# A change to a kernel

A Trainium2 kernel in raw Bass. Each change is traced through the code before it is run; then its result is given, and at the end why.

## The inputs

From the reference program:

~~~python
D_MODEL = 1024
BATCH = 1
SEQ = 256
DEPTH = 1
DEC_BATCH = 8
DEC_SEQ = 8
PAST_LEN = 2048
PAGE_SIZE = 128
HEAD_DIM = 64
MIX_WIDTH = D_MODEL
CONV_CH = MIX_WIDTH // 4
CONV_K = 31
NSA_HEADS = MIX_WIDTH // 2 // HEAD_DIM
NSA_KV_HEADS = max(1, NSA_HEADS // 4)
GQA_GROUP = NSA_HEADS // NSA_KV_HEADS
CMP_BLOCK = 64
SEL_BLOCK = 64
N_SEL = 16
WINDOW = 512
Q_BLOCK = 64
FORCE_SCORE = 1e4
RET_HEADS = MIX_WIDTH // 4 // HEAD_DIM
RET_CHUNK = 128
N_EXPERTS = 32
TOP_K = 4
D_FF = D_MODEL
SWIGLU_LIMIT = 7.0
SWIGLU_ALPHA = 1.702
MOE_BLOCK = 128
PLE_DIM = 256
DEEPNORM_ALPHA = (2 * DEPTH) ** 0.25
DEEPNORM_BETA = (8 * DEPTH) ** -0.25
LN_EPS = 1e-5
NEG_INF = -1e30
TINY = 1e-30
COL_CONV = 2 * CONV_CH
COL_Q = NSA_HEADS * HEAD_DIM
COL_KV = 6 * NSA_KV_HEADS * HEAD_DIM
COL_GATE = 3 * NSA_HEADS
COL_RET = 4 * RET_HEADS * HEAD_DIM
IN_COLS = COL_CONV + COL_Q + COL_KV + COL_GATE + COL_RET
kernel_name = 'hybrid_conv_nsa_retention_moe_decoder_step'
~~~

The reference program's inputs, by name, type and shape:

~~~text
x_prompt: float32 [1, 256, 1024]
x_sample: float32 [8, 8, 1024]
p_prompt: float32 [1, 1, 256, 256]
p_sample: float32 [1, 8, 8, 256]
cache_nsa_kv: float32 [1, 160, 128, 4, 2, 64]
cache_win_kv: float32 [1, 8, 512, 2, 2, 64]
state_ret: float32 [1, 8, 4, 64, 64]
state_conv: float32 [1, 8, 30, 256]
page_table: int32 [8, 16]
w_in: float32 [1, 1024, 2840]
w_out: float32 [1, 1024, 1024]
conv_w: float32 [1, 31, 256]
conv_b: float32 [1, 256]
conv_ln_g: float32 [1, 256]
conv_ln_b: float32 [1, 256]
ret_norm_g: float32 [1, 256]
ln1_g: float32 [1, 1024]
ln1_b: float32 [1, 1024]
w_router: float32 [1, 1024, 32]
b_router: float32 [1, 32]
w_up: float32 [1, 32, 1024, 2048]
b_up: float32 [1, 32, 2048]
w_down: float32 [1, 32, 1024, 1024]
b_down: float32 [1, 32, 1024]
w_ple: float32 [1, 256, 1024]
w_plg: float32 [1, 1024, 1024]
ln2_g: float32 [1, 1024]
ln2_b: float32 [1, 1024]
~~~

## The kernel

This version passes the check below. Parts that the changes do not touch are left out, as marked.

~~~python
import math
F = 4
D, NPR, NB, TS = 1024, 256, 8, 8
NSM = NB * TS
NT = NPR + NSM
KT = D // 128
HD, HEADS, KV, GQ = 64, 8, 2, 4
PAST, PAGE = 2048, 128
NPG = PAST // PAGE
WIN = 512
RH, CC, CK = 4, 256, 31
NE, TOPK, FF, PLE = 32, 4, 1024, 256
CAP = 128
ROUNDS = -(-NT // CAP)
ENTRY = 16
HALF = CAP // 2
ALPHA = 2 ** 0.25
EPS, TINY, NEG = 1e-5, 1e-30, -1e30
LIMIT, SALPHA = 7.0, 1.702
MT = [128, 128, 64]
TQ, TCK, TSK, TWK, TRQ, TRK, TA, TG, TCV, TSV, TWV, TGATE, TRV, TRG = 0, 4, 5, 6, 7, 9, 11, 13, 15, 16, 17, 18, 19, 21
NTILE = 23
def const_layout():
# ... lines 24 to 28 left out
    for group in (sizes, late):
        at = 0
# ... lines 31 to 35 left out
def constants():
# ... lines 37 to 57 left out
    ds = q[None, :] - q[:, None]
# ... lines 59 to 126 left out
def build(nc, A, O):
# ... lines 128 to 132 left out
    MUL, ADD, SUB, MAXOP = ALU.mult, ALU.add, ALU.subtract, ALU.max
    JOB = jobs()
    LAY, NCONST, NLATE, LATE = const_layout()
    TE, VE, SE, GE = nc.tensor, nc.vector, nc.scalar, nc.gpsimd
    ctx = ExitStack()
    with ctx:
        def sem(name):
            return ctx.enter_context(nc.semaphore(name))
        def many(name, n):
            return [sem(f"{name}{k}") for k in range(n)]
        SLOT = 2048
        YCOLS = 2 * D + 3 * 128
        SIZE = 52960 - 8 * SLOT - YCOLS
        with nc.sbuf_tensor("early", [128, 8 * SLOT], f32) as early_part, nc.sbuf_tensor("early_rows", [128, YCOLS], f32) as early_rows:
            pass
        w_hi = ctx.enter_context(nc.sbuf_tensor("w_hi", [128, 3, SLOT], f32r))
        w_lo = ctx.enter_context(nc.sbuf_tensor("w_lo", [128, 3, SLOT], f32r))
        x_split = ctx.enter_context(nc.sbuf_tensor("x_split", [128, 4, 8 * CAP], f32r))
        y_part = ctx.enter_context(nc.sbuf_tensor("y_part", [128, YCOLS], f32))
        arena = ctx.enter_context(nc.sbuf_tensor("arena", [128, SIZE], f32))
        page_ids = ctx.enter_context(nc.sbuf_tensor("page_ids", [1, NB * NPG], i32))
# ... lines 154 to 156 left out
        h_dram = nc.dram_tensor("h_dram", [NT, D], f32).ap()
        slot_dram = nc.dram_tensor("slot_dram", [CAP * ROUNDS * NE, ENTRY], i32).ap()
        y_dram = nc.dram_tensor("y_dram", [NT * TOPK, D], f32).ap()
        conv_w = ctx.enter_context(nc.sbuf_tensor("conv_w", [128, 2, CK + 1], f32))
        psum = ctx.enter_context(nc.psum_tensor("psum", [128, 8, 512], f32))
# ... lines 162 to 167 left out
        class Cut:
            def __init__(self, at, end, of=None):
                self.at, self.end, self.of = at, end, arena if of is None else of
            def take(self, *dims):
                a = self.of[:, self.at:self.at + math.prod(dims)]
                self.at += math.prod(dims)
                assert self.at <= self.end, (dims, self.at, self.end)
                return split(a, dims)
# ... lines 176 to 185 left out
        w_out = Cut(0, U0).take(KT, D)
        w_plg = Cut(0, 4 * SLOT, early_part).take(KT, D)
        w_ple = Cut(4 * SLOT, 5 * SLOT, early_part).take(2, D)
# ... lines 189 to 197 left out
        ident, ones = const("ident"), const("ones")
# ... lines 199 to 209 left out
        assert xc.at <= X0 + 3072 + 4096
        xc.at = X0 + 3072 + 4096
# ... lines 212 to 224 left out
        mx, nmx, sums, fac = sm.take(4), sm.take(4), sm.take(4), sm.take(4)
# ... lines 226 to 236 left out
        assert ru.at <= C0 - NPR and su.at <= C0 - NPR
        acc = Cut(U0, C0).take(3, D)
        h = Cut(U0 + 3 * D, C0).take(3, D)
        ln = Cut(R0, M0).take(2, D)
        ec = Cut(X0, SIZE)
        wr, br, pT = ec.take(KT, NE), ec.take(NE), ec.take(2, NT)
        bup = ec.take(NE, 16)
        NI = ROUNDS * NE
        Mk, G = ec.take(3, NE), ec.take(3, NE)
        lg, top8, idxf, neg_top = ec.take(NE), ec.take(3, 8), ec.take(3, TOPK), ec.take(3)
        g4, gsum = ec.take(3, TOPK), ec.take(3)
# ... lines 248 to 254 stand in the diff
        gg, uu = ec.take(8, CAP), ec.take(8, CAP)
        onehot, weighted = split(gg.rearrange("p a b -> p (a b)")[:, 0:3 * TOPK * NE], (3, TOPK, NE)), \
            split(uu.rearrange("p a b -> p (a b)")[:, 0:3 * TOPK * NE], (3, TOPK, NE))
        act_sb = Cut(U0 + 6 * D, C0).take(8, CAP)
        xg = ec.take(D)
        slots = ec.take(NI, ENTRY).bitcast(i32)
        entries = ec.take(3, TOPK, ENTRY).bitcast(i32)
        chunk_in = [arena[:, k * SLOT:(k + 1) * SLOT] for k in range(4)] + [arena[:, R0:R0 + SLOT], arena[:, M0:M0 + SLOT]]
        assert SLOT <= KT * NT and SLOT == 2 * D
        many_i = page_ids
# ... lines 265 to 271 stand in the diff
        const_in, late_in, x_in, ids_in = sem("const_in"), sem("late_in"), sem("x_in"), sem("ids_in")
        w_in_here, cmp_here, sel_here = many("w_in_here", 4), many("cmp_here", 2), many("sel_here", NB)
        batch_means = sem("batch_means")
        conv_in, vec_in, wout_in, plg_in, ple_in = sem("conv_in"), sem("vec_in"), sem("wout_in"), sem("plg_in"), sem("ple_in")
        sin_in, xrow_in, ln1_in, ln2_in, moe_in = sem("sin_in"), sem("xrow_in"), sem("ln1_in"), sem("ln2_in"), sem("moe_in")
        vnew_in = sem("vnew_in")
        conv_e, conv_ready = sem("conv_e"), sem("conv_ready")
        gsig_ready, qbd_ready = sem("gsig_ready"), sem("qbd_ready")
        means_ready, cmp_max, cmp_exp, pcm_ready = sem("means_ready"), sem("cmp_max"), sem("cmp_exp"), sem("pcm_ready")
        pgc_ready = sem("pgc_ready")
        s_max, s_exp, s_fac, s_scaled = sem("s_max"), sem("s_exp"), sem("s_fac"), sem("s_scaled")
        pmean_ready, pc_max, pc_exp, pc_ready = sem("pmean_ready"), sem("pc_max"), sem("pc_exp"), sem("pc_ready")
        p_max, p_exp, p_fac, p_scaled = sem("p_max"), sem("p_exp"), sem("p_fac"), sem("p_scaled")
        kd_ready, qd_ready, rets_ready = sem("kd_ready"), sem("qd_ready"), sem("rets_ready")
        ret_e, ret_done, convn_in, conv_sig, mix_ready = sem("ret_e"), sem("ret_done"), sem("convn_in"), sem("conv_sig"), sem("mix_ready")
        states_ready = sem("states_ready")
        h_ready, top_ready, top_exp, sig_e = sem("h_ready"), sem("top_ready"), sem("top_exp"), sem("sig_e")
        mask_ready, G_ready, items_ready, rank_ready = sem("mask_ready"), sem("G_ready"), sem("items_ready"), sem("rank_ready")
        w_here, hi_ready, lo_ready, chunk_used = many("w_here", 6), sem("hi_ready"), sem("lo_ready"), sem("chunk_used")
        act_hi_ready, act_lo_ready = sem("act_hi_ready"), sem("act_lo_ready")
# ... lines 292 to 298 stand in the diff
        rows_out, states_out, wincopy_out, conv_out = sem("rows_out"), sem("states_out"), sem("wincopy_out"), sem("conv_out")
        dve_step, act_step, pool_step, dve_loop, dve_tail = sem("dve_step"), sem("act_step"), sem("pool_step"), sem("dve_loop"), sem("dve_tail")
        def bank(job):
            return JOB[job] % 8
        def ps(job):
            return psum[:, bank(job), :]
        def full(eng, job):
            eng.wait_ge(bank_full[bank(job)], JOB[job] // 8 + 1)
        def freed(eng, job):
# ... lines 308 to 313 left out
            def seen(ins):
                n[0] += 1
                ins.then_inc(s, 1)
                eng.wait_ge(s, start + n[0])
            seen.count = n
            return seen
        PER = 12
# ... lines 321 to 323 left out
        def page_loader(eng):
            regs = [eng.alloc_register(f"page{n}") for n in range(4)]
            def page_loads(b, dst, part, here):
                with eng.Fori(0, NPG // 4) as k:
                    eng.load(regs, page_ids[0:1, bass.ds(k * 4 + b * NPG, 4)])
                    pages = [eng.snap(reg, min_val=0, max_val=A["pages"].shape[0] - 1) for reg in regs]
                    for n, page in enumerate(pages):
                        eng.dma_start(dst[:, bass.ds(k * 1024 + n * 256, 256)],
                                      A["pages"][bass.ds(page, 1), :, part * 256:part * 256 + 256].rearrange("a p n -> (a p) n"))\
                            .then_inc(here, 16)
# ... lines 334 to 339 left out
        def _(sp):
# ... lines 341 to 374 left out
            sp.wait_ge(rows_out, 16 * 13)
# ... lines 376 to 386 left out
            def weights_to(e, c, buf):
                if c < 8:
                    dst, src = chunk_in[buf], up[e, c] if isinstance(e, int) else up[bass.ds(e, 1), c].rearrange("e p n -> (e p) n")
                else:
                    dst = chunk_in[buf].rearrange("p (a n) -> p a n", a=2)
                    src = down[e, c - 8] if isinstance(e, int) else down[bass.ds(e, 1), c - 8].rearrange("e p a n -> (e p) a n")
# ... lines 393 to 404 left out
            def next_weights(s, e, c, buf):
                sp.wait_ge(lo_ready, s + 1)
# ... lines 407 to 437 left out
            sp.wait_ge(hu_turned, n_items * 2)
            sp.dma_start(ln2, A["ln"][:, 2:4]).then_inc(ln2_in, 16)
            sp.wait_ge(y_sent, n_items * 16 + 16)
# ... lines 441 to 446 left out
        def _(pe):
            def mm(out, lhsT, rhs, start, stop):
                return TE.matmul(out, lhsT, rhs, start=start, stop=stop, skip_group_check=True)
# ... lines 450 to 482 left out
            half = [slice(b2 * 64, b2 * 64 + 64) for b2 in range(2)]
# ... lines 484 to 516 left out
            def sample_output(p, b2):
                job, cols, b = ("o", p), half[b2], 2 * p + b2
# ... lines 519 to 628 left out
            for c in range(3):
# ... lines 630 to 653 left out
                if c < 2:
# ... lines 655 to 657 left out
                    for hh in range(RH):
                        last = mm(ps(job)[head(hh), (hh // 2) * 64:(hh // 2) * 64 + 64], kd[:, hh * 64:hh * 64 + 64],
# ... lines 660 to 668 left out
            for z in range(2):
                job = ("ri", z)
                open_bank(pe, job)
                for hh in (z, z + 2):
                    for b in range(NB):
                        last = mm(ps(job)[0:64, hh * 64:hh * 64 + 64], q_wide[head(hh), hh // 2, b],
                                  s_in[head(hh), hh // 2, b], b == 0, b == NB - 1)
                close(last, job)
            for hp in range(2):
                job = ("rS_s", hp)
                open_bank(pe, job)
                for hh in (2 * hp, 2 * hp + 1):
                    last = mm(ps(job)[head(hh), :], kd[0:64, hh * 64:hh * 64 + 64], v_wide[0:64, hh], True, True)
# ... lines 682 to 696 left out
            for m in range(3):
                freed(pe, ("mx", m))
                for c in range(2):
                    job = ("wo", m, c)
                    open_bank(pe, job)
                    for k in range(KT):
                        last = mm(ps(job)[0:MT[m], :], mixT[:, k, tok(m)], w_out[:, k, c * 512:c * 512 + 512], k == 0, k == KT - 1)
# ... lines 704 to 714 left out
            for m in range(3):
# ... lines 716 to 719 left out
                for k in range(KT):
                    last = mm(ps(job)[0:MT[m], 0:NE], hT[:, k, tok(m)], wr[:, k], k == 0, k == KT - 1)
# ... lines 722 to 724 left out
            def gated_embedding(m):
                for c in range(2):
                    for what, w, x, K in (("plg", w_plg, hT, KT), ("ple", w_ple, pT, 2)):
                        job = (what, m, c)
                        open_bank(pe, job)
                        for k in range(K):
                            last = mm(ps(job)[0:MT[m], :], x[:, k, tok(m)], w[:, k, c * 512:c * 512 + 512], k == 0, k == K - 1)
# ... lines 732 to 734 left out
            for m in range(3):
                job = ("rank", m)
                open_bank(pe, job)
                for j in range(m + 1):
                    w = const("lower") if j == m else ones
                    last = mm(ps(job)[0:MT[m], 0:NE], w[0:MT[j], 0:MT[m]], Mk[0:MT[j], j], j == 0, j == m)
# ... lines 741 to 743 left out
            for j in range(3):
                last = mm(ps(job)[:, 0:NE], ones[0:MT[j], :], Mk[0:MT[j], j], j == 0, j == 2)
# ... lines 746 to 755 left out
            for m in range(3):
                for c in range(2):
                    job = ("bd", m, c)
                    open_bank(pe, job)
                    close(mm(ps(job)[0:MT[m], :], GTs[0:NE, tok(m)], bdn[0:NE, c * 512:c * 512 + 512], True, True), job)
            for job in list(JOB)[-8:]:
                freed(pe, job)
            def turn_x(i):
                pe.wait_ge(xg_here, i * 16 + 16)
# ... lines 765 to 786 stand in the diff
                def product(passes):
                    for k in range(KT):
                        pe.wait_ge(hi_ready, s + (k + 1))
                        for n_pass, (x, w) in enumerate(passes):
                            if w is w_lo:
                                pe.wait_ge(lo_ready, s + (k + 1))
                            for n in range(4):
                                final = k == KT - 1 and n_pass == len(passes) - 1
                                last = mm(psum[0:CAP, n, :], x[:, k], w[:, k_at(k), n * 512:n * 512 + 512], k == 0 and n_pass == 0, final)
                                if final and n < 3:
                                    last.then_inc(up_done, 1)
                        last.then_inc(chunk_used, 1)
                first = 0 if isinstance(s, int) and s % (NE * PER) == 0 else 8
                def k_at(k):
                    return (first + k) % 3
                with pe.If(many_slots > 0):
# ... lines 803 to 825 stand in the diff
                    pe.wait_ge(turned_read, i * 2 + 2)
# ... lines 827 to 833 stand in the diff
                up_product(i0, i0 * PER, is_many(i0))
                turn_x(i0 + 1)
                item(i0, r == 0, 1)
                with pe.Fori(1, NE - 2) as e:
# ... lines 838 to 843 stand in the diff
            for r in range(1, ROUNDS):
                with pe.If(n_items > r * NE):
                    stream(r)
        @block.scalar
        def _(act):
            seen = steps(act, act_step)
            def root(n, v):
                act.wait_ge(var_ready, n + 1)
                SE.activation(v, v, ACT.Sqrt).then_inc(std_ready, 1)
            def take(job, *pairs):
                full(act, job)
                for dst, src in pairs:
                    last = SE.activation(dst, src, ACT.Copy)
                last.then_inc(bank_free[bank(job)], 1)
# ... lines 858 to 866 left out
            for j in range(NTILE):
                full(act, ("proj", j))
                scale = 0.125 if j in (TQ, TQ + 1, TQ + 2, TQ + 3, TRK, TRK + 1) else 1.0
                SE.activation(uT[:, j], ps(("proj", j))[:, 0:NT], ACT.Copy, scale=scale).then_inc(bank_free[bank(("proj", j))], 1)
# ... lines 871 to 874 left out
            SE.activation(uT[:, TG:TG + 2], uT[:, TG:TG + 2], ACT.Sigmoid).then_inc(conv_e, 1)
            for m in range(3):
# ... lines 877 to 881 left out
                SE.activation(gsig[0:M, m], gateR[0:M, m], ACT.Sigmoid).then_inc(gsig_ready, 1)
# ... lines 883 to 888 left out
            def exp_s(p, n):
                a, b = ((0, 576), (576, 2688))[n]
                act.wait_ge(s_max, 2 * p + n + 1)
                SE.activation(S[:, a:b], S[:, a:b], ACT.Exp, bias=nmx[:, n + 1:n + 2],
                              accum_out=sums[:, n + 1:n + 2]).then_inc(s_exp, 1)
            def scale_s(p, n):
                a, b = ((0, 576), (576, 2688))[n]
                act.wait_ge(s_fac, 2 * p + n + 1)
                SE.activation(S[:, a:b], S[:, a:b], ACT.Copy, scale=fac[:, n + 1:n + 2]).then_inc(s_scaled, 1)
            for p in range(4):
                exp_s(p, 0)
                act.wait_ge(cmp_max, p + 1)
                SE.activation(st, st, ACT.Exp, bias=nmx[:, 0:1], accum_out=sums[:, 0:1]).then_inc(cmp_exp, 1)
# ... lines 902 to 912 left out
            SE.activation(pcs, pcs, ACT.Exp).then_inc(pc_exp, 1)
            def soften(m):
                Kq = 128 * (m // 8 + 1)
                for b2 in range(2):
                    act.wait_ge(p_max, 2 * m + b2 + 1)
                    SE.activation(Sp[:, m % 4, b2, 0:Kq], Sp[:, m % 4, b2, 0:Kq], ACT.Exp, bias=nmxp[:, m % 4, b2:b2 + 1],
                                  accum_out=sump[:, m % 4, b2:b2 + 1]).then_inc(p_exp, 1)
            def scale_p(m):
                act.wait_ge(p_fac, m + 1)
                Kq = 128 * (m // 8 + 1)
                for b2 in range(2):
                    last = SE.activation(Sp[:, m % 4, b2, 0:Kq], Sp[:, m % 4, b2, 0:Kq], ACT.Copy, scale=facp[:, m % 4, b2:b2 + 1])
# ... lines 925 to 939 left out
            SE.activation(sig[:, 0:2], rgR[:, 0:2], ACT.Sigmoid).then_inc(ret_e, 1)
            SE.activation(sig[0:64, 2], rgR[0:64, 2], ACT.Sigmoid).then_inc(ret_e, 1)
# ... lines 942 to 945 left out
            for m in range(3):
# ... lines 947 to 949 left out
                SE.activation(sig[0:M, m], convR[0:M, m], ACT.Sigmoid).then_inc(conv_sig, 1)
            for m in range(3):
                root(6 + m, rstd2[0:MT[m]])
            for m in range(3):
                M = MT[m]
                act.wait_ge(top_ready, m + 1)
                SE.activation(g4[0:M, m], top8[0:M, m, 0:4], ACT.Exp, bias=neg_top[0:M, m:m + 1], accum_out=gsum[0:M, m:m + 1]).then_inc(top_exp, 1)
            for m in range(3):
                M = MT[m]
                for c in range(2):
# ... lines 960 to 963 left out
                    SE.activation(sg[0:M, 0:512], ps(job)[0:M], ACT.Sigmoid).then_inc(bank_free[bank(job)], 1)
            def high(s, at, buf):
                act.wait_ge(w_here[buf], s // 6 * 16 + 16)
                act.wait_ge(chunk_used, s + 1)
                SE.activation(w_hi[:, at], chunk_in[buf], ACT.Copy).then_inc(hi_ready, 1)
            act.wait_ge(states_out, 32)
            act.wait_ge(rows_out, 16 * 13)
            full(act, ("ple", 2, 1))
            def rows_copy(i):
                act.wait_ge(x_turned, i + 1)
                SE.activation(x_hi.rearrange("p (a k) n -> p a (k n)", a=2), psum[:, 6:8, :], ACT.Copy).then_inc(xhi_ready, 1)
            def hidden_copy(i, used):
                for n in range(4):
                    if n < 3:
                        act.wait_ge(up_done, i * 3 + (n + 1))
# ... lines 979 to 994 stand in the diff
                def part(t):
                    act.wait_ge(w_here[(8 + t) % 6], i * 32 + ((8 + t) // 6 * 16 + 16))
                    act.wait_ge(chunk_used, s + (t + 1))
                    SE.activation(w_hi[:, (8 + t) % 3], chunk_in[(8 + t) % 6], ACT.Copy).then_inc(hi_ready, 1)
# ... lines 999 to 1015 stand in the diff
                part(10)
                if end < NE - 1:
                    rows_copy(i + 2)
                part(11)
            def stream(r):
                i0 = r * NE
                for c in range(3):
                    high(i0 * PER + c, c % 3, c % 6)
                rows_copy(i0)
                for c in range(3, 8):
                    high(i0 * PER + c, c % 3, c % 6)
                hidden_copy(i0, i0 * PER + 8)
                rows_copy(i0 + 1)
                item(i0, True, 1)
                with act.Fori(1, NE - 2) as e:
                    item(i0 + e, False, 2)
                item(i0 + NE - 2, False, NE - 1)
                item(i0 + NE - 1, False, NE)
            stream(0)
            act.wait_ge(items_ready, 1)
            n_items = act.value_load(items_i[0:1, 0:1], min_val=NE, max_val=NI)
            for r in range(1, ROUNDS):
                with act.If(n_items > r * NE):
# ... lines 1039 to 1042 left out
        def _(dve):
            seen = steps(dve, dve_step)
            def take(job, *pairs):
                full(dve, job)
                for dst, src in pairs:
                    last = VE.tensor_copy(dst, src)
                last.then_inc(bank_free[bank(job)], 1)
                freed(dve, job)
# ... lines 1051 to 1056 left out
            def normed(seen, src, dst, n, width, mvt, stt, rs):
# ... lines 1058 to 1062 left out
                seen(VE.tensor_scalar(dst, src, mvt[:, 0:1], rs, SUB, MUL))
# ... lines 1064 to 1093 left out
            for kind, t in enumerate((TCK, TCV)):
# ... lines 1095 to 1098 left out
            for g in range(2):
                gp = slice(g * 64, g * 64 + 64)
# ... lines 1101 to 1112 left out
            def add_bias(p):
                if p:
                    full(dve, ("pt", p - 1, 5))
                for c in range(6):
# ... lines 1117 to 1122 left out
                    else:
                        at = 640 + 512 * (c - 2)
                        last = VE.scalar_tensor_tensor(out=S[:, at:at + 512], in0=ps(job), scalar=const("chunkbase")[:, c - 2:c - 1],
# ... lines 1126 to 1170 left out
            for p in range(4):
# ... lines 1172 to 1183 left out
                cols = slice(NPR + 16 * p, NPR + 16 * p + 16)
# ... lines 1185 to 1224 left out
            VE.tensor_tensor(pcs, pcs, mc8.unsqueeze(2).to_broadcast([128, 16, 4]), SUB).then_inc(pc_max, 1)
# ... lines 1226 to 1322 left out
            for m in range(3):
# ... lines 1324 to 1332 left out
                for hh in range(RH):
                    x = retR[0:M, m, hh * 64:hh * 64 + 64]
                    last = VE.tensor_scalar(x, x, mv[0:M, hh, 0:1], rstd[0:M, hh:hh + 1], SUB, MUL)
# ... lines 1336 to 1343 left out
            for m in range(3):
                M, job = MT[m], ("mx", m)
                t = slice(m * 128, m * 128 + M)
# ... lines 1347 to 1351 left out
            for m in range(3):
# ... lines 1353 to 1359 left out
                normed(seen, acc[0:M, m], h[0:M, m], 2, D, mv2[0:M], stats2[0:M], rstd2[0:M])
# ... lines 1361 to 1387 left out
            def gated_embedding(m):
                M = MT[m]
                for c in range(2):
                    cols = slice(c * 512, c * 512 + 512)
# ... lines 1392 to 1395 left out
                    VE.tensor_tensor(acc[0:M, m, cols], s, ps(job)[0:M], MUL).then_inc(bank_free[bank(job)], 1)
                    freed(dve, job)
                    seen(VE.scalar_tensor_tensor(out=acc[0:M, m, cols], in0=h[0:M, m, cols], scalar=ALPHA,
                                                 in1=acc[0:M, m, cols], op0=MUL, op1=ADD))
# ... lines 1400 to 1407 left out
            for m in range(3):
                freed(dve, ("rank", m))
            seen(VE.tensor_reduce(rank.rearrange("p m k -> p (m k)"), by_choice(weighted), AX, ADD))
            round_step = float(NE - CAP * NI)
            VE.tensor_scalar(past1, rank, CAP - 0.5, round_step, ALU.is_gt, MUL)
            VE.tensor_scalar(past2, rank, 2 * CAP - 0.5, round_step, ALU.is_gt, MUL)
            seen(VE.scalar_tensor_tensor(out=flat, in0=rank, scalar=float(NI), in1=idxf, op0=MUL, op1=ADD))
            seen(VE.tensor_tensor(flat, flat, past1, ADD))
            seen(VE.tensor_tensor(flat, flat, past2, ADD))
# ... lines 1417 to 1429 stand in the diff
            seen(VE.tensor_reduce(r1[:, 4:5], lg[:, 0:ROUNDS], AX, ADD))
            seen(VE.tensor_scalar(r1[:, 4:5], r1[:, 4:5], float(NE), None, MUL))
            VE.tensor_copy(items_i[0:1, 0:1], r1[0:1, 4:5]).then_inc(items_ready, 1)
            dve.wait_ge(top_exp, 3)
            seen(VE.reciprocal(gsum, gsum))
            seen(VE.tensor_tensor(g4, g4, gsum.unsqueeze(2).to_broadcast([128, 3, TOPK]), MUL))
            seen(VE.tensor_tensor(by_choice(weighted), by_choice(onehot),
                                  g4.rearrange("p m k -> p (m k)").unsqueeze(2).to_broadcast([128, 3 * TOPK, NE]), MUL))
            VE.tensor_reduce(G, weighted.rearrange("p m k e -> p m e k"), AX, ADD).then_inc(G_ready, 1)
# ... lines 1439 to 1441 left out
            take(("GT",), (GTs[0:NE], ps(("GT",))[0:NE, 0:NT]))
            for m in range(3):
                M = MT[m]
                for c in range(2):
                    job = ("bd", m, c)
                    full(dve, job)
                    a = acc[0:M, m, c * 512:c * 512 + 512]
                    VE.tensor_tensor(a, a, ps(job)[0:M], ADD).then_inc(bank_free[bank(job)], 1)
# ... lines 1450 to 1455 stand in the diff
            def low(s, at, buf):
                dve.wait_ge(hi_ready, s + 1)
                VE.tensor_tensor(w_lo[:, at], chunk_in[buf], w_hi[:, at].bitcast(f32), SUB).then_inc(lo_ready, 1)
            def is_many(i):
                return dve.value_load(many_i[0:1, bass.ds(i, 1)], min_val=0, max_val=1)
            def rows_low(i, many_slots):
                turned = psum[:, 6:8, :].rearrange("p a (k n) -> p (a k) n", n=CAP)
                with dve.If(many_slots > 0):
                    dve.wait_ge(xhi_ready, i + 1)
                    VE.tensor_tensor(x_lo, turned, x_hi.bitcast(f32), SUB).then_inc(xlo_ready, 1)
# ... lines 1466 to 1480 stand in the diff
                    dve.wait_ge(dve_loop, i * LINKS * 2 + (at + weight))
                    last = VE.tensor_scalar(g, g, LIMIT, None, ALU.min)
                    if g_done:
                        last.then_inc(g_ready, 1)
                    dve.wait_ge(turned_read, i * 2 + turned + bank_read - 1)
                    VE.tensor_scalar(u, u, LIMIT, -LIMIT, ALU.min, MAXOP).then_inc(dve_loop, weight)
                    dve.wait_ge(dve_loop, i * LINKS * 2 + (at + 2 * weight))
                    if g_done:
# ... lines 1489 to 1500 stand in the diff
                    with dve.If(many_slots > 0 if many_here else many_slots < 1):
                        cols = slice(0, CAP if many_here else HALF)
                        dve.wait_ge(dve_loop, i * LINKS * 2 + LINKS * 2)
# ... lines 1504 to 1515 stand in the diff
                def part(t):
# ... lines 1517 to 1540 stand in the diff
                for c in range(3):
                    low(i0 * PER + c, c % 3, c % 6)
# ... lines 1543 to 1555 stand in the diff
            for r in range(1, ROUNDS):
                with dve.If(n_items > r * NE):
                    stream(r)
            tail = steps(dve, dve_tail)
            dve.wait_ge(ln2_in, 16)
            for m in range(3):
                M = MT[m]
                a = acc[0:M, m]
                dve.wait_ge(y_here[m], 32 if m == 2 else 16)
                for k in range(TOPK):
                    row = (y_tok[m][:, k * D:(k + 1) * D] if m < 2 else
                           chunk_in[4 + k // 2][0:M, k % 2 * D:(k % 2 + 1) * D])
                    tail(VE.scalar_tensor_tensor(out=a, in0=row, scalar=g4[0:M, m, k:k + 1], in1=a, op0=MUL, op1=ADD))
                normed(tail, a, a, 2, D, mv2[0:M], stats2[0:M], rstd2[0:M])
# ... lines 1570 to 1572 left out
        def _(pool):
# ... lines 1574 to 1601 left out
            for m in range(2):
                pool.dma_start(O["nsa_p"][m * 128:m * 128 + 128], kvR[:, m, 0:4]).then_inc(rows_out, 16)
                pool.dma_start(O["win_p"][m * 128:m * 128 + 128], kvR[:, m, 4:6]).then_inc(rows_out, 16)
            pool.dma_start(O["nsa_s"], kvR[0:64, 2, 0:4]).then_inc(rows_out, 16)
            for b in range(NB):
                rows = kvR[b * TS:(b + 1) * TS, 2, 4:6].rearrange("p a b -> p (a b)")
                pool.dma_start(O["win_s"][b, WIN - TS:WIN], rows).then_inc(rows_out, 16)
# ... lines 1609 to 1616 left out
            for m in range(3):
                for k in range(TOPK):
                    pool.indirect_dma_start(out=slot_dram, out_offset=bass.IndirectOffsetOnAxis(ap=flat_i[0:MT[m], m, k:k + 1], axis=0),
                                            in_=entries[0:MT[m], m, k], in_offset=None).then_inc(slots_full, 16)
            pool.wait_ge(slots_full, 16 * 3 * TOPK)
            pool.dma_start(slots, slot_dram.rearrange("(p n) c -> p n c", p=CAP)).then_inc(y_sent, 16)
            pool.wait_ge(y_sent, 16)
            pool.wait_ge(h_stored, 48)
            pool.wait_ge(xg_clear, 1)
            def gather(i):
                pool.indirect_dma_start(out=xg, out_offset=None, in_=h_dram,
                                        in_offset=bass.IndirectOffsetOnAxis(ap=slots[:, i, 0:1].bitcast(u32), axis=0),
                                        bounds_check=NT - 1, oob_is_err=False).then_inc(xg_here, 16)
            def scatter(i):
                pool.wait_ge(y_ready, i + 1)
                pool.indirect_dma_start(out=y_dram, out_offset=bass.IndirectOffsetOnAxis(ap=slots[:, i, 1:2].bitcast(u32), axis=0),
                                        in_=y_rows, in_offset=None, bounds_check=NT * TOPK - 1, oob_is_err=False).then_inc(y_sent, 16)
            def stream(r):
                i0 = r * NE
                if r:
                    pool.wait_ge(x_turned, i0)
                gather(i0)
                for e in range(1, NE):
                    pool.wait_ge(x_turned, i0 + e)
                    gather(i0 + e)
                    if e >= 2:
                        scatter(i0 + e - 2)
                scatter(i0 + NE - 2)
                scatter(i0 + NE - 1)
            stream(0)
            pool.wait_ge(items_ready, 1)
            n_items = pool.value_load(items_i[0:1, 0:1], min_val=NE, max_val=NI)
            for r in range(1, ROUNDS):
                with pool.If(n_items > r * NE):
# ... lines 1651 to 1656 left out
            pool.wait_ge(rows_out, 16 * 13)
# ... lines 1658 to 1660 left out
def lay_out(x):
# ... lines 1662 to 1664 left out
    rows = np.concatenate([a["x_prompt"].reshape(NPR, D), a["x_sample"].reshape(NSM, D)])
    pr = np.concatenate([a["p_prompt"].reshape(NPR, PLE), a["p_sample"].reshape(NSM, PLE)])
    w = a["w_in"][0]
    at = {}
    o = 0
    for name, n in (("a", 256), ("g", 256), ("q", 512), ("kv", 768), ("gate", 24), ("rq", 256), ("rk", 256), ("rv", 256), ("rg", 256)):
        at[name] = w[:, o:o + n]
# ... lines 1672 to 1674 left out
    cols = [q[:, :, i].reshape(D, 128) for i in range(4)] + [kv[:, 0], kv[:, 2], kv[:, 4]]
    cols += [at["rq"], at["rk"], at["a"], at["g"], kv[:, 1], kv[:, 3], kv[:, 5], at["gate"], np.zeros((D, 104), w.dtype), at["rv"], at["rg"]]
    cols = np.concatenate(cols, 1)
# ... lines 1678 to 1733 left out
~~~

## The check

Each version is built for the chip and then run in the instruction-level simulator with its race detector on. The run must end, and the outputs must be finite and agree with the reference within bounds. A version can fail by a data race, a semaphore race, a deadlock, NaN or inf, wrong values, a read of memory that it has not written, or a refusal by the build. The simulator fills memory that was never written with NaN and refuses most reads of bytes that still belong to an earlier tile.

## Change 1, to the kernel above

~~~diff
--- before.py
+++ after.py
@@ -248,7 +248,7 @@
         rank, past1, past2, flat = ec.take(3, TOPK), ec.take(3, TOPK), ec.take(3, TOPK), ec.take(3, TOPK)
         r1 = ec.take(8)
         stats2, mv2, rstd2 = ec.take(2, 6), ec.take(2), ec.take(1)
-        turner, turn_fold, few, many_f = ec.take(HALF), ec.take(HALF), ec.take(NI + 8), ec.take(NI + 8)
+        folder, many_f = ec.take(HALF), ec.take(NI + 8)
         GTs = ec.take(NT)
         hu = ec.take(2 * FF)
         ln2 = split(hu, (2, D))
@@ -265,7 +265,7 @@
         bdn = hu[:, 0:D]
         sg = hu[:, D:2 * D]
         assert ec.at <= SIZE
-        y_rows = y_part[:, 0:D]
+        y_rows, y_low = y_part[:, 0:D], y_part[0:HALF, D:2 * D]
         y_tok = [arena[:, 0:2 * SLOT], arena[:, 2 * SLOT:4 * SLOT]]
         x_hi, x_lo, act_hi, act_lo = (x_split[:, k].rearrange("p (k n) -> p k n", k=8) for k in range(4))
         bank_full, bank_free = many("bank_full", 8), many("bank_free", 8)
@@ -292,7 +292,7 @@
         h_stored, slots_clear, entries_in, flat_ready = sem("h_stored"), sem("slots_clear"), sem("entries_in"), sem("flat_ready")
         slots_full, xg_clear, xg_here = sem("slots_full"), sem("xg_clear"), sem("xg_here")
         x_turned, xhi_ready, xlo_ready = sem("x_turned"), sem("xhi_ready"), sem("xlo_ready")
-        up_done, hu_ready, turner_ready = sem("up_done"), sem("hu_ready"), sem("turner_ready")
+        up_done, hu_ready, folder_ready, y_half = sem("up_done"), sem("hu_ready"), sem("folder_ready"), sem("y_half")
         hu_turned, turned_read, g_ready, e_ready, act_ready = sem("hu_turned"), sem("turned_read"), sem("g_ready"), sem("e_ready"), sem("act_ready")
         y_stored, var_ready, std_ready = sem("y_stored"), sem("var_ready"), sem("std_ready")
         y_ready, y_sent, y_here, y_out = sem("y_ready"), sem("y_sent"), many("y_here", 3), sem("y_out")
@@ -765,22 +765,22 @@
                 for k in range(KT):
                     last = turn(psum[:, 6 + k // 4, (k % 4) * CAP:(k % 4 + 1) * CAP], xg[:, k * 128:k * 128 + 128])
                 last.then_inc(x_turned, 1)
-            def turn_half(rhs, inc):
+            def turn_half(rhs, to):
                 for s in range(2):
                     for j in range(8):
                         cols = hu[:, 2 * j * 128 + s:2 * (j + 1) * 128:2]
-                        last = mm(psum[:, 6 + s, j * HALF:(j + 1) * HALF], cols, rhs, True, True)
-                last.then_inc(hu_turned, inc)
-            def turn_hidden(i, many_slots, x_next):
+                        last = mm(psum[:, to + s, j * HALF:(j + 1) * HALF], cols, rhs, True, True)
+                return last
+            def turn_hidden(i, many_slots, x_next, begin):
                 pe.wait_ge(hu_ready, i * 4 + 4)
-                pe.wait_ge(turner_ready, i + 1)
                 pe.wait_ge(xlo_ready, x_next)
                 with pe.If(many_slots > 0):
-                    turn_half(turner, 1)
-                    pe.wait_ge(turned_read, i * 2 + 1)
-                    turn_half(ident[:, HALF:CAP], 1)
+                    turn_half(ident[:, 0:HALF], 6).then_inc(hu_turned, 1)
+                    if not begin:
+                        pe.wait_ge(y_ready, i)
+                    turn_half(ident[:, HALF:CAP], 4).then_inc(hu_turned, 1)
                 with pe.If(many_slots < 1):
-                    turn_half(turner, 2)
+                    turn_half(folder, 6).then_inc(hu_turned, 2)
             def up_product(i, s, many_slots):
                 pe.wait_ge(xhi_ready, i + 1)
                 pe.wait_ge(xlo_ready, i + 1)
@@ -803,23 +803,29 @@
                     product(((x_hi, w_hi), (x_lo, w_hi), (x_hi, w_lo)))
                 with pe.If(many_slots < 1):
                     product(((x_hi, w_hi), (x_hi, w_lo)))
-            def down_product(i, s, first):
+            def down_product(i, s, first, many_slots):
                 pe.wait_ge(act_hi_ready, i + 1)
                 pe.wait_ge(act_lo_ready, i + 1)
-                for q in range(4):
-                    at = (first + q) % 3
-                    pe.wait_ge(hi_ready, s + (q + 1))
-                    for n_pass, (x, w) in enumerate(((act_hi, w_hi), (act_lo, w_hi), (act_hi, w_lo))):
-                        if w is w_lo:
-                            pe.wait_ge(lo_ready, s + (q + 1))
-                        for a, c in ((0, 0), (0, 1), (1, 0), (1, 1)):
-                            last = mm(psum[0:CAP, 4 + c, :], x[:, 2 * q + a], w[:, at, a * D + c * 512:a * D + c * 512 + 512],
-                                      q == 0 and n_pass == 0 and a == 0, q == 3 and n_pass == 2 and a == 1)
-                    last.then_inc(chunk_used, 1)
+                def product(passes):
+                    for q in range(4):
+                        at = (first + q) % 3
+                        pe.wait_ge(hi_ready, s + (q + 1))
+                        for n_pass, (x, w) in enumerate(passes):
+                            if w is w_lo:
+                                pe.wait_ge(lo_ready, s + (q + 1))
+                            for a, c in ((0, 0), (0, 1), (1, 0), (1, 1)):
+                                last = mm(psum[0:CAP, 4 + c, :], x[:, 2 * q + a], w[:, at, a * D + c * 512:a * D + c * 512 + 512],
+                                          q == 0 and n_pass == 0 and a == 0, q == 3 and n_pass == len(passes) - 1 and a == 1)
+                        last.then_inc(chunk_used, 1)
+                with pe.If(many_slots > 0):
+                    product(((act_hi, w_hi), (act_lo, w_hi), (act_hi, w_lo)))
+                with pe.If(many_slots < 1):
+                    product(((act_hi, w_hi), (act_hi, w_lo)))
             def is_many(i):
                 return pe.value_load(many_i[0:1, bass.ds(i, 1)], min_val=0, max_val=1)
             def item(i, begin, end):
-                turn_hidden(i, is_many(i), i + 1 if end == NE else i + 2)
+                here = is_many(i)
+                turn_hidden(i, here, i + 1 if end == NE else i + 2, begin)
                 if end < NE:
                     up_product(i + 1, i * PER + 8, is_many(i + 1))
                 if end < NE - 1:
@@ -827,7 +833,7 @@
                     turn_x(i + 2)
                 if not begin:
                     pe.wait_ge(y_ready, i)
-                down_product(i, i * PER + (16 if end < NE else 8), 16 if end < NE else 8)
+                down_product(i, i * PER + (16 if end < NE else 8), 16 if end < NE else 8, here)
             def stream(r):
                 i0 = r * NE
                 turn_x(i0)
@@ -838,6 +844,7 @@
                     item(i0 + e, False, 2)
                 item(i0 + NE - 2, False, NE - 1)
                 item(i0 + NE - 1, False, NE)
+            pe.wait_ge(folder_ready, 1)
             pe.wait_ge(items_ready, 1)
             n_items = pe.value_load(items_i[0:1, 0:1], min_val=NE, max_val=NI)
             stream(0)
@@ -979,16 +986,28 @@
                     else:
                         act.wait_ge(chunk_used, used + 3)
                     SE.activation(hu[0:CAP, n * 512:n * 512 + 512], psum[0:CAP, n, :], ACT.Copy).then_inc(hu_ready, 1)
-            def result_copy(i, used):
+            def is_many(i):
+                return act.value_load(many_i[0:1, bass.ds(i, 1)], min_val=0, max_val=1)
+            def result_copy(i, used, many_slots):
                 act.wait_ge(chunk_used, used + 3)
                 act.wait_ge(y_sent, i * 16 + 16)
-                SE.activation(y_rows.rearrange("p (c n) -> p c n", c=2), psum[:, 4:6, :], ACT.Copy).then_inc(y_ready, 1)
-            def squash(i):
+                with act.If(many_slots > 0):
+                    SE.activation(y_rows[:, 0:512], psum[:, 4, :], ACT.Copy).then_inc(y_half, 1)
+                    SE.activation(y_rows[:, 512:D], psum[:, 5, :], ACT.Copy).then_inc(y_ready, 1)
+                with act.If(many_slots < 1):
+                    SE.activation(y_low.rearrange("p (c n) -> p c n", c=2), psum[HALF:CAP, 4:6, :], ACT.Copy).then_inc(y_half, 1)
+            def squash(i, many_slots):
                 act.wait_ge(g_ready, i + 1)
-                SE.activation(act_sb, gg, ACT.Sigmoid, scale=SALPHA).then_inc(e_ready, 1)
-            def hidden_high(i):
+                with act.If(many_slots > 0):
+                    SE.activation(act_sb, gg, ACT.Sigmoid, scale=SALPHA).then_inc(e_ready, 1)
+                with act.If(many_slots < 1):
+                    SE.activation(act_sb[:, :, 0:HALF], gg[:, :, 0:HALF], ACT.Sigmoid, scale=SALPHA).then_inc(e_ready, 1)
+            def hidden_high(i, many_slots):
                 act.wait_ge(act_ready, i + 1)
-                SE.activation(act_hi, act_sb, ACT.Copy).then_inc(act_hi_ready, 1)
+                with act.If(many_slots > 0):
+                    SE.activation(act_hi, act_sb, ACT.Copy).then_inc(act_hi_ready, 1)
+                with act.If(many_slots < 1):
+                    SE.activation(act_hi[:, :, 0:HALF], act_sb[:, :, 0:HALF], ACT.Copy).then_inc(act_hi_ready, 1)
             def item(i, begin, end):
                 s = i * PER + 8
                 n = PER if end < NE else 4
@@ -999,17 +1018,18 @@
                 for t in range(3):
                     part(t)
                 if not begin:
-                    result_copy(i - 1, s)
+                    result_copy(i - 1, s, is_many(i - 1))
+                here = is_many(i)
                 if n == 4:
-                    squash(i)
-                    hidden_high(i)
+                    squash(i, here)
+                    hidden_high(i, here)
                     part(3)
-                    result_copy(i, s + 4)
+                    result_copy(i, s + 4, here)
                     return
                 part(3)
-                squash(i)
+                squash(i, here)
                 part(4)
-                hidden_high(i)
+                hidden_high(i, here)
                 for t in range(5, 10):
                     part(t)
                 hidden_copy(i + 1, s + 8)
@@ -1417,13 +1437,12 @@
             VE.tensor_copy(flat_i[:, :, :], flat).then_inc(flat_ready, 1)
             job = ("count",)
             full(dve, job)
-            seen(VE.memset(few, 0.0))
+            seen(VE.memset(many_f, 0.0))
             for n in range(ROUNDS):
-                last = VE.tensor_scalar(few[:, n * NE:(n + 1) * NE], ps(job)[:, 0:NE], float(CAP * n + HALF), -1.0, ALU.is_gt, ADD)
+                last = VE.tensor_scalar(many_f[:, n * NE:(n + 1) * NE], ps(job)[:, 0:NE], float(CAP * n + HALF), None, ALU.is_gt)
             seen(last)
-            seen(VE.tensor_scalar(many_f, few, 1.0, None, ADD))
             seen(VE.tensor_copy(many_i[0:1, 0:NI + 8], many_f[0:1]))
-            seen(VE.tensor_scalar(turn_fold, ident[:, HALF:CAP], -1.0, None, MUL))
+            VE.tensor_tensor(folder, ident[:, 0:HALF], ident[:, HALF:CAP], ADD).then_inc(folder_ready, 1)
             VE.tensor_reduce(r1[:, 3:4], ps(job)[:, 0:NE], AX, MAXOP).then_inc(bank_free[bank(job)], 1)
             freed(dve, job)
             seen(VE.tensor_scalar(lg[:, 0:ROUNDS], const("iota")[:, 0:ROUNDS], float(CAP), r1[:, 3:4], MUL, ALU.is_lt))
@@ -1450,6 +1469,7 @@
                     freed(dve, job)
             dve.wait_ge(G_ready, 1)
             VE.memset(gg, 0.0)
+            VE.memset(act_sb, 0.0)
             VE.memset(act_lo.bitcast(f32), 0.0)
             seen(VE.memset(r1[:, 6:7], 0.0))
             VE.memset(r1[:, 6:7], 0.0).then_inc(chunk_used, 3)
@@ -1466,15 +1486,12 @@
                 with dve.If(many_slots < 1):
                     dve.wait_ge(xhi_ready, i + 1)
                     VE.tensor_tensor(x_hi[:, :, HALF:], turned[:, :, 0:HALF], x_hi[:, :, 0:HALF].bitcast(f32), SUB).then_inc(xlo_ready, 1)
-            def set_turner(i):
-                VE.scalar_tensor_tensor(out=turner, in0=turn_fold, scalar=few[:, bass.ds(i, 1)], in1=ident[:, 0:HALF], op0=MUL, op1=ADD)\
-                    .then_inc(turner_ready, 1)
             LINKS = 5
             def hidden_rows(i, e, many_slots):
                 bias = bup[:, bass.ds(e, 1)].rearrange("p a (s j) -> p (a s) j", s=2)
-                sums = [psum[:, 6 + s, :].rearrange("p (j n) -> p j n", j=8) for s in range(2)]
-                def half(cols, turned, bank_read, g_done, weight, at):
+                def half(cols, at_bank, turned, bank_read, g_done, weight, at):
                     dve.wait_ge(hu_turned, i * 2 + turned)
+                    sums = [psum[:, at_bank + s, :].rearrange("p (j n) -> p j n", j=8) for s in range(2)]
                     g, u = gg[:, :, cols], uu[:, :, cols]
                     VE.tensor_tensor(g, sums[0], bias[:, 0].unsqueeze(2).to_broadcast([128, 8, HALF]), ADD).then_inc(dve_loop, weight)
                     VE.tensor_tensor(u, sums[1], bias[:, 1].unsqueeze(2).to_broadcast([128, 8, HALF]), ADD).then_inc(turned_read, bank_read)
@@ -1489,12 +1506,12 @@
                         dve.wait_ge(g_ready, i + 1)
                     return g, u
                 with dve.If(many_slots > 0):
-                    g, u = half(slice(0, HALF), 1, 1, False, 1, 0)
+                    g, u = half(slice(0, HALF), 6, 1, 1, False, 1, 0)
                     VE.scalar_tensor_tensor(out=u, in0=u, scalar=1.0, in1=g, op0=ADD, op1=MUL).then_inc(dve_loop, 1)
-                    g, u = half(slice(HALF, CAP), 2, 1, True, 1, 3)
+                    g, u = half(slice(HALF, CAP), 4, 2, 1, True, 1, 3)
                     VE.scalar_tensor_tensor(out=u, in0=u, scalar=1.0, in1=g, op0=ADD, op1=MUL).then_inc(dve_loop, 5)
                 with dve.If(many_slots < 1):
-                    g, u = half(slice(0, HALF), 1, 2, True, 2, 0)
+                    g, u = half(slice(0, HALF), 6, 1, 2, True, 2, 0)
                     VE.scalar_tensor_tensor(out=u, in0=u, scalar=1.0, in1=g, op0=ADD, op1=MUL).then_inc(dve_loop, 6)
             def hidden_product(i, many_slots):
                 for many_here in (True, False):
@@ -1504,12 +1521,17 @@
                         dve.wait_ge(e_ready, i + 1)
                         VE.tensor_tensor(act_sb[:, :, cols], uu[:, :, cols], act_sb[:, :, cols], MUL).then_inc(act_ready, 1)
             def hidden_low(i, many_slots):
-                for many_here in (True, False):
-                    with dve.If(many_slots > 0 if many_here else many_slots < 1):
-                        cols = slice(0, CAP if many_here else HALF)
-                        dve.wait_ge(act_hi_ready, i + 1)
-                        VE.tensor_tensor(act_lo[:, :, cols], act_sb[:, :, cols], act_hi[:, :, cols].bitcast(f32), SUB).then_inc(act_lo_ready, 1)
-            def item(i, e, end):
+                dve.wait_ge(act_hi_ready, i + 1)
+                with dve.If(many_slots > 0):
+                    VE.tensor_tensor(act_lo, act_sb, act_hi.bitcast(f32), SUB).then_inc(act_lo_ready, 1)
+                with dve.If(many_slots < 1):
+                    VE.tensor_tensor(act_hi[:, :, HALF:], act_sb[:, :, 0:HALF], act_hi[:, :, 0:HALF].bitcast(f32), SUB).then_inc(act_lo_ready, 1)
+            def result_sum(i, many_slots):
+                with dve.If(many_slots < 1):
+                    dve.wait_ge(y_half, i + 1)
+                    VE.tensor_tensor(y_rows[0:HALF].rearrange("p (c n) -> p c n", c=2), psum[0:HALF, 4:6, :],
+                                     y_low.rearrange("p (c n) -> p c n", c=2), ADD).then_inc(y_ready, 1)
+            def item(i, e, begin, end):
                 s = i * PER + 8
                 n = PER if end < NE else 4
                 here = is_many(i)
@@ -1517,24 +1539,23 @@
                     low(s + t, (8 + t) % 3, (8 + t) % 6)
                 for t in range(3):
                     part(t)
+                if not begin:
+                    result_sum(i - 1, is_many(i - 1))
                 hidden_rows(i, e, here)
                 if n == 4:
                     hidden_product(i, here)
                     hidden_low(i, here)
                     part(3)
+                    result_sum(i, here)
                     return
                 part(3)
                 hidden_product(i, here)
                 part(4)
                 hidden_low(i, here)
-                for t in range(5, 8):
+                for t in range(5, 11):
                     part(t)
-                set_turner(i + 1)
-                part(8)
-                part(9)
                 if end < NE - 1:
                     rows_low(i + 2, is_many(i + 2))
-                part(10)
                 part(11)
             def stream(r):
                 i0 = r * NE
@@ -1543,13 +1564,12 @@
                 rows_low(i0, is_many(i0))
                 for c in range(3, 8):
                     low(i0 * PER + c, c % 3, c % 6)
-                set_turner(i0)
                 rows_low(i0 + 1, is_many(i0 + 1))
-                item(i0, 0, 1)
+                item(i0, 0, True, 1)
                 with dve.Fori(1, NE - 2) as e:
-                    item(i0 + e, e, 2)
-                item(i0 + NE - 2, NE - 2, NE - 1)
-                item(i0 + NE - 1, NE - 1, NE)
+                    item(i0 + e, e, False, 2)
+                item(i0 + NE - 2, NE - 2, False, NE - 1)
+                item(i0 + NE - 1, NE - 1, False, NE)
             dve.wait_ge(items_ready, 1)
             n_items = dve.value_load(items_i[0:1, 0:1], min_val=NE, max_val=NI)
             stream(0)
~~~

### Trace

1. Hunks in order.
- Arena cut: `turner, turn_fold, few` go; `folder` (64 columns) comes; the arena shrinks.
- `y_low = y_part[0:HALF, D:2 * D]` is new; semaphores `folder_ready`, `y_half` replace `turner_ready`.
- PE `turn_hidden`: many-case second half goes to banks 4, 5, after `y_ready >= i` instead of `turned_read >= 2i+1`; few-case uses `folder` in banks 6, 7.
- PE `down_product`: three passes for many, two for few; `item` passes `here`; PE waits `folder_ready`.
- ACT: `is_many`; `result_copy`, `squash`, `hidden_high` branch; few-case writes `y_low` from `psum[HALF:CAP, 4:6]`.
- DVE: `many_f` computed directly; `folder` built; `memset(act_sb)` added; `set_turner` removed; `half` takes a bank; `hidden_low` few-case writes `act_hi[:, :, HALF:]`; `result_sum` is new; `rows_low` moves after `part(10)`.

2. Few-case values. `rows_low` puts the low part of slots 0..63 into `x_hi[:, :, HALF:]`, so `hu` rows 0..63 and 64..127 are two partial sums. Old `turner` was `turn_fold * few + ident[:, 0:HALF]` = (−1)(−1)·`ident[:, HALF:CAP]` + `ident[:, 0:HALF]`, which equals `folder`. For many, `few` = 0 gave `ident[:, 0:HALF]`, now used directly. `is_gt` alone equals the old (`is_gt` − 1) + 1; columns 96..103 change from 1 to 0, and the largest index read is 95. In the down product `act_hi` columns 0..63 hold high parts and 64..127 low parts, so rows p and p+64 of banks 4, 5 sum to the full product. `result_sum` adds them through `y_low`. The arithmetic agrees.

3. Counts per item. `y_half`: +1 in either ACT branch. `y_ready`: +1 from ACT (many) or DVE (few). `hu_turned`: 1+1 or 2. `turned_read`: 1+1 or 2. `dve_loop`: many 1+1+1+1+1+5 = 10, few 2+2+6 = 10, matching `LINKS * 2`. `chunk_used`: 4 per down product in both branches. For i = 0, 15, 31 `result_sum` waits `y_half >= 1, 16, 32`, and only `result_copy(i)` reaches that value.

4. Can `y_ready` increments from two engines pass each other? Item i−1 few, item i many: ACT's increment waits `chunk_used >= used + 3`, i.e. `down_product(i)`, which PE starts after `y_ready >= i`. The reverse order: DVE's increment for i waits `y_half >= i+1`, which also follows `down_product(i)`. Each increment is therefore chained behind the previous one. At a `begin` item of round 1, `result_copy` waits `y_sent >= i*16+16`, which includes `scatter(i-1)` and its wait on `y_ready >= i`.

5. Deadlock in few-case steady state? With s = 12i+8: DVE `result_sum(i-1)` needs ACT `result_copy(i-1, s)`, which needs `chunk_used >= s+3`. With the initial 3, up(0) brings 11, up(1) 19, down(0) 23 = 20+3 for i = 1. Down(0) needs chunks 16..19, which are ACT and DVE `part(8..11)` of item 0. DVE `part(11)` now follows `rows_low(2)`, as before; `rows_copy(2)` follows ACT `part(10)` and needs only `turn_x(2)`, which precedes down(0). ACT `part(0..2)` of item 1 (chunks 20..22) need `chunk_used >= 21..23`, met by down(0). `y_sent >= 16` for item 0 is the slot load; for item 1, `scatter(0)` follows `gather(2)` and `y_ready >= 1`. `turn_hidden(i)` for many waits `y_ready >= i`, which comes from ACT or DVE before either needs `hu_turned` of item i. No cycle forms.

6. Banks 4, 5, many-case. Writer `turn_half(..., 4)` against readers of item i−1: the ACT copies of bank 4 then bank 5, with `y_ready` on the second, or DVE `result_sum`, which follows `y_half`. PE waits `y_ready >= i`. That the bank 4 copy has finished when the bank 5 copy signals needs completion order on ScalarE; the Trainium skill, "PSUM — Partial Sum Buffer", states strict FIFO queues, not completion order. No printed wait of PE is on that `y_half` increment. This is left as a doubt, many-case only. DVE's reads of banks 4, 5 against `down_product(i)`: it waits `act_lo_ready >= i+1`, which chains through `act_hi_ready`, `act_ready`, `dve_loop >= 10i+10`, and the wait on `turned_read >= 2i+2` inside `half`. Closed. With `begin` at i = 0, PE has run `freed` on the last eight jobs. At i = 32, `begin` is False on PE (`r == 0`), so `y_ready` is waited.

7. Banks 6, 7 without the `turned_read >= 2i+1` wait: the second half no longer writes there. `turn_x(i+2)` still waits `turned_read >= i*2+2`. The removed `turner_ready` wait guarded only `turner`.

8. Few-case bank 4, 5 readers. ACT reads partitions 64..127, DVE reads 0..63 after `y_half`, so they never overlap. The ACT copy reads from partition 64 and writes from partition 0; the Trainium skill does not say this is refused. `result_sum` has one PSUM input and one SBUF input, both from partition 0, which respects the one-PSUM-input limit.

9. `y_low` and `y_rows` reuse. ACT rewrites `y_low` for item i after down(i), which follows `y_ready >= i`, attached to DVE's read. DVE writes `y_rows[0:HALF]` after `y_half`, which follows `y_sent >= i*16+16`. First write of `y_low` precedes its first read. Earlier users of `y_part` columns 1024..2047 are in lines left out.

10. Does `scatter` read unwritten bytes? It names `in_=y_rows`, all 128 partitions. In the few-case only rows 0..63 are now written; before, `result_copy` wrote all 128. If item 0 is few, which a mean of 40 against the threshold 64 makes likely, rows 64..127 of `y_part[:, 0:D]` have no printed writer under that name. `y_part` begins after 2·3·2048 + 4·1024 = 16384 = 8·SLOT columns, exactly where `early_rows` lay, so earlier data there belongs to the earlier tensor if it was written through `early_rows`. The new memsets cover `act_sb`, not `y_rows`. Slots 64..127 should be out of bounds, but the source pattern still spans them. Whether another write to `y_part` exists, for example in the early phase, is in lines left out. On the printed lines this read has no writer.

11. `act_hi` upper columns. DVE writes them after `act_hi_ready >= i+1`; the previous reader down(i−1) is behind `hidden_high(i)`, since ACT's `result_copy(i-1)` waited for it. `act_lo` is untouched in few items. `memset(act_sb, 0.0)` carries no increment, but the following `seen(VE.memset(r1...))` and ACT's waits on `g_ready` stand between it and the first ACT write; it sits beside the like memsets of `gg` and `act_lo`, and DVE completion order is not stated. `act_sb` at `U0 + 6 * D` may alias earlier buffers whose cuts are left out.

12. `folder` is written before `folder_ready`, waited once by PE. ACT reads `many_i` first in `item(0)`, after chunks tied to `chunk_used`, whose initial 3 comes after DVE's `seen` on `many_i`. The ACT branches hold two value registers at once, a small need.

13. Weighing. Counts, values and waits close in steps 2 to 5, 7 to 9 and 12. Doubts remain in steps 6 and 11. Step 10 is met at `scatter(0)` on every schedule when item 0 is few: a 128-partition read of `y_rows` whose rows 64..127 no printed line writes, over bytes that the earlier `early_rows` tensor held. The forecast is a refused read of unwritten or foreign memory, with a pass possible if an unprinted line writes `y_part`.

Verdict before the run: it reads memory that it has not written, or goes out of bounds (chance of passing: 42 in 100).

### Result

The version read memory that it had not written, or went out of bounds.

~~~text
RuntimeError: Attempt to read data for sbuf tensor y_part (id: 11) accessed memory that's potentially conflicting with
  - early_rows (line 146, 
~~~

## Trying a fix

Step 10 found it: `scatter(i)` reads all of `y_rows`, a slice of `y_part` (id 11), while a few item fills only rows 0..63. Rows 64..127 still belong to `early_rows`, which the message places at line 146; the text is cut there.

~~~diff
--- before.py
+++ after.py
@@ -996,4 +996,5 @@
                     SE.activation(y_rows[:, 512:D], psum[:, 5, :], ACT.Copy).then_inc(y_ready, 1)
                 with act.If(many_slots < 1):
+                    SE.activation(y_rows[HALF:CAP].rearrange("p (c n) -> p c n", c=2), psum[HALF:CAP, 4:6, :], ACT.Copy)
                     SE.activation(y_low.rearrange("p (c n) -> p c n", c=2), psum[HALF:CAP, 4:6, :], ACT.Copy).then_inc(y_half, 1)
             def squash(i, many_slots):
~~~

In a few item ACT now fills `y_rows[HALF:CAP]` behind the same `chunk_used` and `y_sent` waits as the old full copy, and DVE fills rows 0..63, so `scatter` finds all 128 rows written. No count changes. The new copy carries no increment and relies on the later `y_half`, as the helper `take` does with its last copy. The remaining risk is a second fault behind this one. Chance of passing: 77 in 100.

The patched version passed the check.

The run confirms that writing `y_rows[HALF:CAP]` ends the refusal, and so that the unowned bytes were rows 64..127; the patched version was not run on a chip. The patch gives every row of the source a writer. If the bounds check drops rows 64..127, as is likely, it only quiets the check, since those bytes reach no output. Every few item now copies the upper rows of banks 4 and 5 twice, where one write of those rows before the first `scatter` should be enough.

## Why change 1 failed

The deciding rule comes from the message: most reads under a tensor's name are refused while the bytes belong to an earlier tensor. Before the change, `result_copy` wrote all 128 partitions of `y_rows` for every item, and that protected the source pattern of `scatter`.

The added copy likely changes no output: `bounds_check=NT * TOPK - 1, oob_is_err=False` is meant to drop the empty slots, whose fill is not printed. Likely only the checker objects.

The trace in hindsight. Step 10 decided it: "In the few-case only rows 0..63 are now written", with the 16384-column overlay on `early_rows`.

Step 10 left open whether a left-out line writes those rows, and inferred from the mean of 40 that item 0 is likely few. The message and the pass after the added copy support its reading. Step 9 left earlier users of `y_part` to unprinted lines. Step 1 is wrong that the arena shrinks: `SIZE` is unchanged, and only the columns taken from it fall, by 168; the verdict does not rest on this.

The doubts of steps 6 and 11 were not reported. The patched version keeps the two ACT copies of the many-case and `VE.memset(act_sb, 0.0)` without an increment; its simulator pass settles nothing about the chip.

To carry over. When a change narrows a buffer's writer to some partitions in one branch, check every reader's full access pattern, including an indirect DMA source whose extra rows are meant to be dropped by a bounds check. Confirm that each row it spans is written under the new tensor's name, above all where that tensor overlays an earlier one.
